# A change to a kernel

A Trainium2 kernel in raw Bass. Each change is traced through the code before it is run; then its result is given, and at the end why.

## The inputs

From the reference program:

~~~python
D_MODEL = 1024
BATCH = 1
SEQ = 256
DEPTH = 2
MEM_LEN = 256
HEAD_DIM = 64
EPS = 1e-6
A_WIDTH = D_MODEL // 2
A_HEADS = A_WIDTH // HEAD_DIM
MOBA_BLOCK = 256
MOBA_TOPK = 3
MOBA_QCHUNK = 64
B_HEADS = 4
B_VW = D_MODEL // 4
B_DV = B_VW // B_HEADS
B_DK = B_DV // 2
B_KW = B_HEADS * B_DK
GATE_RANK = 16
GATE_TEMP = 16.0
GLA_CHUNK = 64
M_WIDTH = D_MODEL // 4
M_HEADS = 4
M_DH = M_WIDTH // M_HEADS
IN_SPLITS = (A_WIDTH, A_WIDTH, A_WIDTH, A_WIDTH,
             B_KW, B_KW, B_VW, B_VW, GATE_RANK,
             M_WIDTH, M_WIDTH)
IN_PROJ = sum(IN_SPLITS)
DEPTH_2 = 1
HG_HEADS = 8
HG_KDIM = 128
HG_VDIM = 128
HG_CHUNK = 64
HG_WIDTH_K = HG_HEADS * HG_KDIM
HG_WIDTH_V = HG_HEADS * HG_VDIM
MLA_HEADS = 8
MLA_Q_RANK = 384
MLA_KV_RANK = 256
MLA_NOPE = 128
MLA_ROPE = 64
MLA_VDIM = 128
MLA_QK_DIM = MLA_NOPE + MLA_ROPE
ROPE_THETA = 10000.0
Q_BLOCK = 128
N_BRANCH = 2
IN_COLS = sum(IN_SPLITS_2)
N_GROUPS = 8
EXPERTS_PER_GROUP = 8
TOP_K_IN_GROUP = 2
EXPERT_FF = 512
def setup_inputs(seed=0):
    out = dict(first_inputs(seed))
    for name, value in second_inputs(seed + 1).items():
        if name != "x":
            out[name + "_2"] = value
    return out
def setup_inputs(seed=0):
    import zlib
    import numpy as np
    out = dict(_drawn_inputs(seed))
    spreads = {}
    factors = {'g_pre': 4.266,
     'g_q_moba': 3.509,
     'g_k_moba': 7.122,
     'g_gla_out': 5.162,
     'g_mem': 8.0,
     'g_q_mem': 8.0,
     'g_k_mem': 7.326,
     'attn_norm_w_2': 3.013,
     'hg_out_norm_w_2': 21.8,
     'mla_q_norm_w_2': 8.0,
     'mla_kv_norm_w_2': 8.0,
     'router_group_b_2': 32.232,
     'router_expert_b_2': 46.352,
     'final_norm_w_2': 8.084,
     'hg_lower_bound_2': 4.0,
     'ffn_norm_w_2': 8.0,
     'router_group_w_2': 4.666,
     'router_expert_w_2': 4.92,
     'expert_w1_2': 4.604,
     'expert_w3_2': 4.298,
     'expert_w2_2': 4.328}
    for name, (base, spread) in spreads.items():
        noise = np.random.default_rng([zlib.crc32(name.encode()), seed]).standard_normal(out[name].shape)
        drawn = base * np.exp(spread * noise) if base else spread * noise
        out[name] = __import__('jax').numpy.asarray(drawn.astype(out[name].dtype))
    for name, factor in factors.items():
        out[name] = (out[name] * factor).astype(out[name].dtype)
    return out
~~~

## The kernel

This version passes the check below. Parts that the changes do not touch are left out, as marked.

~~~python
from collections import deque
from contextlib import ExitStack, nullcontext
import concourse.bass as bass
from concourse import mybir
F32 = mybir.dt.float32
I32 = mybir.dt.int32
F32R = mybir.dt.float32r
ALU = mybir.AluOpType
ACTF = mybir.ActivationFunctionType
AXX = mybir.AxisListType.X
D = 1024
NE = 64
# ... lines 13 to 54 left out
    def mark(self, sem, *names):
        n = self.count[sem.name] = self.count.get(sem.name, 0) + 1
        self.newest = (sem, n)
        for k in names:
            if self.dry:
                assert k not in self.value, k
                self.value[k] = (sem, n)
            else:
                assert self.value[k] == (sem, n), k
        return sem
# ... lines 65 to 68 left out
    def at(self, *name):
        return (None, 0) if self.dry else self.value[name]
# ... lines 71 to 77 left out
    def wait_ge(self, sem, value):
        if sem is not None and self.met.get(sem.name, 0) < value:
            self.met[sem.name] = value
            self.e.wait_ge(sem, value)
class Nothing:
    def then_inc(self, sem, by):
        return self
# ... lines 85 to 143 left out
def order_of_work(uses):
# ... lines 145 to 147 left out
    P.ends = {}
    P.final = {}
    P.scores = {}
    P.logits = None
    parts = []
    for u, (kind, _, k, n, _) in enumerate(uses):
        if kind == "split":
            parts += [(u, q, n, None) for q in range(k)]
        elif kind == "pair":
            parts += [(u, q % 4, 512, h) for ks in (BY_TURN[1:] if uses[u - 1][0] == "pair" else BY_TURN[:1])
                      for h in range(2) for q in ks]
# ... lines 159 to 181 left out
    def prepare(ahead=NRW - 1):
# ... lines 183 to 190 left out
        if final[u] == cursor[0]:
            P.ends[u] = ("lo", p)
        cursor[0] += 1
        return True
    def take():
# ... lines 196 to 198 left out
        P.ends[u] = ("whole", u)
# ... lines 200 to 222 left out
    def turn(n, k2, done_key):
        B = get()
        add("turn", n, k2, B)
# ... lines 226 to 347 left out
    def layer(l):
        def there(k):
            return ("hT", l, k // 2 * 2) in done
        def projections():
            if l == 0:
                for k2 in range(0, 8, 2):
                    after(4 + k2 // 2, lambda k2=k2: turn("mem", k2, ("mT", k2)))
# ... lines 355 to 417 left out
        def outs():
# ... lines 419 to 424 left out
            for h, k in [(h, k) for ks in BY_TURN for h in range(2) for k in ks]:
# ... lines 426 to 429 left out
                if k == 3:
                    add("residual", l, h, bs[h])
                    put(*bs[h])
                    for k2 in (4 * h, 4 * h + 2):
                        after(1 + h + k2 % 4 // 2, lambda k2=k2: turn(l + 1, k2, ("hT", l + 1, k2)))
# ... lines 435 to 441 left out
    for k2 in range(0, 8, 2):
        turn(0, k2, ("hT", 0, k2))
        if k2 < 4:
# ... lines 445 to 451 left out
        B = get()
# ... lines 453 to 516 left out
        for half in range(2):
# ... lines 518 to 559 left out
    def hgrn():
        def unit(g, t):
            rings, DX, P0, P1 = {}, None, None, None
            for n in range(7):
# ... lines 564 to 579 left out
                if n == 5:
                    add("hg ends", g, t)
# ... lines 582 to 608 left out
        live, before = [], None
# ... lines 610 to 632 left out
    def gates():
        for half in range(2):
# ... lines 635 to 642 left out
        for k2 in range(0, 8, 2):
            after(3 + k2 // 2, lambda k2=k2: turn("oa", k2, ("oaT", k2)))
# ... lines 645 to 652 left out
        for half in range(2):
# ... lines 654 to 658 left out
    def softmaxes():
# ... lines 660 to 662 left out
        for k2 in range(0, 8, 2):
            after(3 + k2 // 2, lambda k2=k2: turn("om", k2, ("omT", k2)))
    run(gates(), softmaxes())
    add("end", "gates")
    def ends():
        for half in range(2):
# ... lines 669 to 672 left out
            for k2 in (4 * half, 4 * half + 2):
                after(3 + k2 % 4 // 2, lambda k2=k2: turn("y", k2, ("yT", k2)))
# ... lines 675 to 689 left out
        def logits():
            P.logits = get()
            add("logits", 0, P.logits)
        chain((1, step("parts", 0, 0)), (1, step("parts", 0, 1)))
        chain((1, turned), (2, logits))
# ... lines 695 to 697 left out
        A, B = get(), get()
# ... lines 699 to 702 left out
        add("logits", 4, P.logits)
        add("parts", 1, 1)
    run(ends())
# ... lines 706 to 708 left out
def program(nc, A, out, cap=CAP):
    with ExitStack() as ctx:
# ... lines 711 to 715 left out
        def rounded(name, kb, k, n):
            return nc.alloc_sbuf_tensor_at(name, [128, k, n], F32R, offset=at0 + int(kb * 1024))
# ... lines 718 to 728 left out
        hr = rounded("hT_hi", 120, 8, 256), rounded("hT_lo", 56, 8, 256)
        oar = rounded("oT_hi", 88, 8, 256), rounded("oT_lo", 176, 8, 256)
        RW = [(rounded(f"w_hi{i}", 32 + 4 * i, 1, 512), rounded(f"w_lo{i}", 34 + 4 * i, 1, 512)) for i in range(NRW)]
        os_ = [(rounded("oS_hi0", 159, 4, 256), rounded("oS_lo0", 68, 4, 256)),
               (rounded("oS_hi1", 108, 4, 256), rounded("oS_lo1", 163, 4, 256))]
        oG = mem(128, 2048).rearrange("p (t d) -> p t d", t=2)
        xk = oG
# ... lines 736 to 750 left out
        mTr = rounded("mT_hi", 64, 8, 256), rounded("mT_lo", 150, 8, 256)
# ... lines 752 to 779 left out
        qpT = mem(158, 1024).rearrange("p (j s) -> p j s", j=4)
        cqT = mem(162, 768).rearrange("p (k s) -> p k s", k=3)
        ckvT = mem(165, 512).rearrange("p (k s) -> p k s", k=2)
        kpT = mem(167, 256)
        sa = mem(64, 2048).rearrange("p (t d) -> p t d", t=2)
        sb_ = mem(72, 2048).rearrange("p (t d) -> p t d", t=2)
        y = mem(80, 2048).rearrange("p (t d) -> p t d", t=2)
        om = mem(168, 2048).rearrange("p (t d) -> p t d", t=2)
        Wr = cst[:, 1152:1728].rearrange("p (k e) -> p k e", k=8)
        fw = cst[:, 128:1152]
        XS = [mem(112 + 8 * i, 2048).rearrange("p (k c) -> p k c", k=8) for i in range(2)]
        OH = rounded("OH", 166, 2, 256)[:, :, :].rearrange("p t (e s) -> p t e s", e=8)
        OC = mem(168, 512).rearrange("p (t e s) -> p t e s", t=2, e=8)
        CT = [mem(170 + i, 256) for i in range(2)]
        H1s, H3s = mem(172, 512), mem(174, 512)
# ... lines 795 to 801 stand in the diff
        cov = mem(177.5, 128).rearrange("p (t e) -> p t e", t=2)
        Lg = mem(178, 144).rearrange("p (t e) -> p t e", t=2)
        tmp, pairs = mem(178.75, 128), mem(179.25, 128)
        reach = mem(200, 256).rearrange("p (t c) -> p t c", t=2)
        R = mem(201, 256)
        weighed = mem(104, 1024).rearrange("p (t c) -> p t c", t=2)
        dump = [mem(32 + 2 * i, 512) for i in range(4)]
        sm_at = [0]
        def sm(n):
            if sm_at[0] + n > 255:
                raise AssertionError("small is full")
            sm_at[0] += n
            return small[:, sm_at[0] - n:sm_at[0]]
        def t2(n):
            return sm(2 * n).rearrange("p (t e) -> p t e", t=2)
# ... lines 817 to 830 left out
        ends = sm(4)
# ... lines 832 to 849 left out
        act_moe = sem("act_moe")
# ... lines 851 to 857 left out
        plan = order_of_work(uses)
        book = Book()
        mark, at, ever = book.mark, book.at, book.ever
        NU = len(uses)
        def slot_of(u):
            s = 6 if u == NU - 1 else u % 2
            return slots[s][:, 0:uses[u][2] * uses[u][3]].rearrange("p (k n) -> p k n", k=uses[u][2])
        def columns(u, k, half):
            plane = slot_of(u)[:, k, :]
            if uses[u][0] == "fold":
                return in_runs(plane, 8)[:, :, 4 * half:4 * half + 4]
            return plane if half is None else plane[:, 512 * half:512 * half + 512]
        def landed(u, k=0):
            if u == 0:
                return s_first[k // 4], 16
# ... lines 873 to 879 stand in the diff
            k = 8 if m % 3 < 2 else 4
            return slots[RING[m % NR]].rearrange("p (k n) -> p k n", k=k)
        def expert_landed(m):
            s = RING[m % NR]
            return s_w[s], 16 * (EARLY[s] + m // NR + 1)
        def operand(lhs, k):
            if lhs[0] == "o":
                hi, lo = os_[k // 4]
                return hi[:, k % 4, :], lo[:, k % 4, :], ("T", lhs, k // 2 * 2)
            hi, lo = {"h": hr, "om": hr, "m": mTr, "oa": oar, "y": oar}[lhs[0]]
            return hi[:, k, :], lo[:, k, :], ("T", {"h": lhs[-1], "m": "mem"}.get(lhs[0], lhs[0]), k // 2 * 2)
        def turned(n, k2):
            pair = slice(k2, k2 + 2)
            if n in (0, 1, 2):
# ... lines 894 to 902 left out
            hi, lo = os_[k2 // 4]
            g = p(f"ggla{n[1]}")[:, 4:6] if k2 == 4 else None
            return oG, g, hi[:, k2 % 4:k2 % 4 + 2, :], lo[:, k2 % 4:k2 % 4 + 2, :]
# ... lines 906 to 913 left out
        def place(a, i, what):
            wid = 512 if a[0] == "mem" else 384
            nS, nP = (0, 3) if a[0] == "mem" else (2, 4)
            j = {"S": i % 2, "P": nS + i % nP, "T": nS + nP + i % 2}[what]
# ... lines 918 to 927 left out
        def tensor(e):
# ... lines 929 to 937 left out
            for kind, *s in plan.steps:
# ... lines 939 to 959 left out
                elif kind == "turn":
                    n, k2, B = s
                    src = turned(n, k2)[0]
                    w.wait_ge(s_id, 16)
                    if n == 0:
                        w.wait_ge(s_x[k2 // 4], 16)
                    elif n == "mem":
                        w.wait_ge(s_mem, 16)
                    elif n in (1, 2):
                        w.wait_ge(*at("new x", n - 1, k2 // 4, 0))
                        w.wait_ge(*at("new x", n - 1, k2 // 4, 1))
# ... lines 971 to 974 left out
                    elif n == "y":
                        w.wait_ge(*at("y", k2 // 4))
                    elif k2 == 4:
                        w.wait_ge(*at("ob", n[1], 1))
                    elif k2 == 6:
                        w.wait_ge(*at("fin", ("mem", n[1]), 3))
                    else:
                        w.wait_ge(*at("gated", n[1], k2))
                    room(B)
                    for k in range(2):
                        for t in range(2):
                            i = e.transpose(ps(B)[:, k * 256 + t * 128:k * 256 + t * 128 + 128],
                                            src[:, t, (k2 + k) * 128:(k2 + k) * 128 + 128], ident)
# ... lines 988 to 1002 left out
                elif kind == "scores":
                    a, i, B = s
                    r = slice(64 * (i % 2), 64 * (i % 2) + 64)
# ... lines 1006 to 1033 left out
                elif kind == "turn p":
                    a, i, B = s
                    P, _ = place(a, i, "P")
# ... lines 1037 to 1039 left out
                elif kind == "values":
                    a, i, B = s
                    T, _ = place(a, i, "T")
# ... lines 1043 to 1047 left out
                    for j, (t, c0, m) in enumerate(SEGS[a[0]]):
                        for kt in range(m // 128):
                            val = {"mem": mv_[a[-1] if a[0] == "mem" else 0], "moba": va, "mla": V}[a[0]]
                            o = e.matmul(ps(B)[:, j * dv:j * dv + dv], T[:, c0 + kt * 128:c0 + kt * 128 + 128],
# ... lines 1052 to 1089 left out
                elif kind == "gla out":
# ... lines 1091 to 1096 left out
                    for h in range(4):
                        hs, vs = slice(h * 128, h * 128 + 128), slice(h * 64, h * 64 + 64)
# ... lines 1099 to 1199 left out
                elif kind == "hg cross":
# ... lines 1201 to 1204 left out
                    for h4 in range(4):
                        hs = slice(h4 * 128, h4 * 128 + 128)
                        i = e.matmul(ps(CX)[:, hs], scr[4][:, hs], scr[5][:, hs], start=True, stop=True)
                    i.then_inc(mark(pe_lin, ("in", *CX)), 1)
                elif kind == "hg out":
# ... lines 1210 to 1216 left out
                    for h4 in range(4):
                        hs = slice(h4 * 128, h4 * 128 + 128)
                        vs = slice((4 * g + h4) * 128, (4 * g + h4) * 128 + 128)
# ... lines 1220 to 1223 left out
                elif kind == "turn x":
                    k0, A_, B = s
                    w.wait_ge(*at("used", plan.final["om",]))
                    room(A_)
                    room(B)
                    for t in range(2):
                        w.wait_ge(*at("new x", 2, k0 // 4, t))
                        for k in range(4):
                            i = e.transpose(ps((A_, B)[k // 2])[:, k % 2 * 256 + t * 128:k % 2 * 256 + t * 128 + 128],
                                            xk[:, t, (k0 + k) * 128:(k0 + k) * 128 + 128], ident)
                            if t and k % 2:
                                i.then_inc(mark(pe_turn, ("in", *(A_, B)[k // 2])), 1)
                elif kind == "logits":
# ... lines 1237 to 1240 left out
                    for k in range(k0, k0 + 4):
                        w.wait_ge(*at("T", 3, k // 2 * 2))
# ... lines 1243 to 1245 left out
                    i.then_inc(mark(pe_full, ("logits", k0)), 1)
# ... lines 1247 to 1262 left out
            def gather(g, n, k):
                B = first_banks[n % 4][:, 0:256] if g == 0 else B7[:, 256:512]
                if g == 0:
                    for half in range(2):
                        for t in range(2):
                            w.wait_ge(*at("glo", half, t))
                    w.wait_ge(*at("ranks out"))
                    if n >= 4:
                        w.wait_ge(*at("x", 0, FIRST[n - 4]))
                else:
                    w.wait_ge(*(at("x", g, k - 1) if k else at("r", g)))
                    w.wait_ge(*ever("ct", 8 * (g - 1) + k - 1))
                for t in range(2):
                    w.wait_ge(*at("oh", "g", g, t))
                    hot, ks = OH[:, t].rearrange("p e s -> p (e s)"), slice(k * 128, k * 128 + 128)
# ... lines 1278 to 1285 stand in the diff
                B = (B4, B5)[which]
                m = 3 * ex + which
                Wn, Xs = expert_slot(m), XS[ex // 8 % 2]
                w.wait_ge(*expert_landed(m))
                if ex:
                    w.wait_ge(*at("ys", ex - 1, which))
                for i in range(2):
                    for j in range(4):
                        k = 2 * j + i
                        w.wait_ge(*at("x", ex // 8, k))
                        o = e.matmul(B[32 * j:32 * j + 32, :], Xs[:, k, q:q + 32], Wn[:, k, :], start=i == 0, stop=i == 1)
                o.then_inc(mark(pe_moe, ("up", ex, which), ("expert", m)), 1)
            def combine(ex, h):
                w.wait_ge(*at("ct", ex))
                w.wait_ge(*at("ys", ex, h))
# ... lines 1301 to 1374 left out
            with e.If(over > 0):
                w.wait_ge(*at("out", 1, 0))
                w.wait_ge(*at("out", 1, 1))
                for i, B in enumerate((*acc[1], B4, B5)):
                    for k in range(2):
                        for t in range(2):
                            o = e.transpose(B[:, k * 256 + t * 128:k * 256 + t * 128 + 128],
                                            xk[:, t, (2 * i + k) * 128:(2 * i + k) * 128 + 128], ident)
# ... lines 1383 to 1412 left out
        def scalar(e):
# ... lines 1414 to 1423 left out
            def copy(o, i, scale=1.0):
                return e.activation(o, i, ACTF.Copy, scale=scale)
# ... lines 1426 to 1444 left out
            for kind, *s in plan.steps:
# ... lines 1446 to 1454 left out
                elif kind == "turn":
                    n, k2, B = s
                    w.wait_ge(s_pk, 16)
                    w.wait_ge(*at("in", *B))
                    _, gain, hi, lo = turned(n, k2)
                    if n == "oa":
                        phase("mixers")
                    elif n == "om":
                        w.wait_ge(*at("used", plan.final["h", 2]))
                    elif n == "y":
                        w.wait_ge(*at("used", plan.final["oa",]))
                    i = ps(B)[:, :].rearrange("p (k s) -> p k s", k=2)
                    if gain is None:
                        o = copy(hi, i)
                    else:
                        copy(hi[:, 0, :], i[:, 0, :], scale=gain[:, 0:1])
                        o = copy(hi[:, 1, :], i[:, 1, :], scale=gain[:, 1:2])
                    o.then_inc(mark(act_turned, ("Thi", n, k2)), 1)
                elif kind == "split":
                    q, = s
                    u, kp, n, half = plan.pieces[q]
# ... lines 1476 to 1482 left out
                    o = copy(hi, src, scale=p(gain)[:, kp:kp + 1] if gain else 1.0)
# ... lines 1484 to 1504 left out
                elif kind == "qkv out":
# ... lines 1506 to 1508 left out
                    for t in range(2):
                        o = copy(vb[:, t, :], ps(bs[1])[:, t * 256:t * 256 + 256], scale=R2[l][:, t:t + 1])
                    o.then_inc(mark(act_out, ("vb", l), ("outA", *bs[1])), 1)
                elif kind == "heads sq":
                    l, what, bs, sq = s
                    heads, n = HEADWISE[what]
                    if what == "mk":
                        w.wait_ge(*at("rstd", "row", "mem"))
                        for t in range(2):
                            w.wait_ge(*at("in", *bs[t]))
                            copy(mv_[l][:, t, :], ps(bs[t])[:, 256:512], scale=SS["mem"][:, t:t + 1]).then_inc(
# ... lines 1520 to 1540 left out
                elif kind == "va out":
                    l, bs = s
                    w.wait_ge(*at("rstd", "row", l))
                    for t in range(2):
                        w.wait_ge(*at("in", *bs[t]))
                        copy(va[:, t, :], ps(bs[t])[:, :], scale=SS[l][:, t:t + 1]).then_inc(
                            mark(act_out, ("V", "moba", l, t), ("outA", *bs[t])), 1)
                elif kind == "turn k":
# ... lines 1549 to 1554 left out
                    copy(dst[:, :, t * 128:t * 128 + 128], ps(B)[:, 0:n * 128].rearrange("p (j s) -> p j s", j=n),
                         scale=g8[what, l] if (what, l) in g8 else p(gain)).then_inc(mark(act_turned, ("qkT", what, l, t), ("outA", *B)), 1)
                elif kind == "exp":
# ... lines 1558 to 1569 left out
                    B = plan.scores[a, i]
# ... lines 1571 to 1574 left out
                elif kind == "turn p":
                    a, i, B = s
                    T, _ = place(a, i, "T")
# ... lines 1578 to 1580 left out
                    copy(T, ps(B)[:, 0:T.shape[1]]).then_inc(mark(act_prob, ("pc", a, i), ("outA", *B)), 1)
# ... lines 1582 to 1610 left out
                elif kind in ("gla collect", "hg collect"):
# ... lines 1612 to 1618 left out
                    for lev, j0, i0, n in regions():
                        o = copy(a3[j0:j0 + n, :, i0:i0 + n], p1[j0:j0 + n, :, i0:i0 + n])
                    o.then_inc(mark(act_lin, far, ("outA", *P1)), 1)
                elif kind == "gla cross":
                    l, CX = s
                    w.wait_ge(*at("in", *CX))
                    copy(attb[2], ps(CX)[:, :]).then_inc(mark(act_lin, ("ax", l), ("outA", *CX)), 1)
                elif kind == "hg cross":
# ... lines 1627 to 1629 left out
                    copy(scr[2], ps(CX)[:, :]).then_inc(mark(act_lin, ("ax2", g), ("outA", *CX)), 1)
# ... lines 1631 to 1642 left out
                elif kind == "sine":
                    i, = s
                    use(SILU)
                    w.wait_ge(*at("rr", i))
                    run((sinT, cosT)[i], rt[:, 128:192], ACTF.Sin).then_inc(mark(act_out, ("rope", i)), 1)
                elif kind == "residual":
                    l, half, bs = s
                    cs = slice(half * 512, half * 512 + 512)
                    for t in range(2):
                        w.wait_ge(*at("new x", l, half, t))
                        run(ntb[t] if l == 2 else oG[:, t, cs], (xk if l == 2 else x)[:, t, cs], ACTF.Square,
                            accum_out=squares[:, 2 * half + t:2 * half + t + 1]).then_inc(
                            mark(act_norm, ("squares", l, half, t)), 1)
                elif kind == "parts":
# ... lines 1657 to 1663 stand in the diff
                    w.wait_ge(*at("lb", "gap"))
                    run(lb[:, 0, :], lb[:, 0, :], ACTF.Sigmoid).then_inc(mark(act_out, ("lb", 0)), 1)
                elif kind == "f out":
                    half, bs, sq = s
                    use(SIGMOID)
                    w.wait_ge(*at("rstd", "row", 2))
                    for t in range(2):
                        w.wait_ge(*ever("F", *sq[t][0:2], sq[t][2] - 1))
                        w.wait_ge(*ever("FA", *sq[t][0:2], sq[t][2] - 1))
                        w.wait_ge(*at("in", *bs[t]))
                        run(sqb[sq[t][1]], ps(bs[t])[:, :], ACTF.Sigmoid, scale=SS[2][:, t:t + 1]).then_inc(
                            mark(act_out, ("f", half, t), ("outA", *bs[t])), 1)
                elif kind == "forget log":
                    half, t, sq = s
# ... lines 1678 to 1681 left out
                elif kind == "spread":
                    B, = s
                    w.wait_ge(*at("in", *B))
                    copy(spread, ps(B)[:, 0:256]).then_inc(mark(act_out, ("spread",), ("outA", *B)), 1)
                elif kind == "turn f":
                    half, t, nt, B = s
                    w.wait_ge(*at("in", *B))
                    copy(kT[:, half * 4:half * 4 + 4, t * 128:t * 128 + 128],
                         ps(B)[:, :].rearrange("p (j s) -> p j s", j=4)).then_inc(
                        mark(act_turned, ("kTd", half, t), ("outA", *B)), 1)
                elif kind == "i out":
                    half, bs = s
                    w.wait_ge(*at("r2", 2))
                    for t in range(2):
                        w.wait_ge(*at("in", *bs[t]))
                        copy(v[:, t, half * 512:half * 512 + 512], ps(bs[t])[:, :], scale=R2[2][:, t:t + 1]).then_inc(
# ... lines 1698 to 1717 left out
                elif kind == "turn ckv":
# ... lines 1719 to 1721 left out
                    copy(kpT[:, t * 128:t * 128 + 128], ps(B)[:, 256:384]).then_inc(
                        mark(act_turned, ("kp", t), ("outA", *B)), 1)
                elif kind == "qn":
# ... lines 1725 to 1728 left out
                    copy(qnT[:, half * 4 + h:half * 4 + h + 2, :].rearrange("p h s -> p (h s)"), ps(B)[:, :],
                         scale=192.0 ** -0.5).then_inc(mark(act_out, ("qn", half * 4 + h), ("outA", *B)), 1)
                elif kind == "turn qp":
                    half, t, nt, B = s
                    w.wait_ge(*at("in", *B))
                    copy(qpT[:, half * 2:half * 2 + 2, t * 128:t * 128 + 128],
                         ps(B)[:, 0:256].rearrange("p (j s) -> p j s", j=2), scale=192.0 ** -0.5).then_inc(
                        mark(act_turned, ("qp", half, t), ("outA", *B)), 1)
                elif kind == "kn":
                    u, h, B = s
                    w.wait_ge(*at("in", *B))
                    copy(knT[:, h:h + 2, :].rearrange("p h s -> p (h s)"), ps(B)[:, :]).then_inc(
                        mark(act_out, ("kn", h), ("outA", *B)), 1)
                elif kind == "mla v":
                    u, t, half, B = s
                    w.wait_ge(*at("in", *B))
                    copy(V[:, t, half * 512:half * 512 + 512], ps(B)[:, :]).then_inc(
# ... lines 1746 to 1767 left out
            run(gx, gx, ACTF.Exp).then_inc(mark(act_moe, ("gx exp",)), 1)
            w.wait_ge(*at("es"))
            run(es, es, ACTF.Exp).then_inc(mark(act_moe, ("es exp",)), 1)
            use(SILU)
            for ex in range(NE):
                w.wait_ge(*at("up", ex, 0))
                w.wait_ge(*ever("h turned", ex - 1, 0))
                copy(H1s.rearrange("p (j f) -> p j f", j=4), B4[:, :].rearrange("p (f j) -> p j f", j=4)).then_inc(
                    mark(act_moe, ("h", ex, 0)), 1)
                w.wait_ge(*at("h turned", ex, 0))
                w.wait_ge(*ever("hid", ex - 2))
                run(sil[ex % 2], B6[:, 0:128], ACTF.Silu).then_inc(mark(act_moe, ("sil", ex)), 1)
                if ex == NE - 1:
                    use(EXP_LN)
                for h in range(1 + (ex == NE - 1)):
                    w.wait_ge(*at("y", ex, h))
                    w.wait_ge(*ever("combined", ex - 1, h))
                    copy(Ys[:, 512 * h:512 * h + 512], (B4, B5)[h][:, :]).then_inc(mark(act_moe, ("ys", ex, h)), 1)
            for t, h in ((0, 0), (1, 0), (0, 1)):
                w.wait_ge(*at("y out", t, h))
                run(dump[t + 2 * h], x[:, t, 512 * h:512 * h + 512], ACTF.Square,
                    accum_out=ends[:, 2 * h + t:2 * h + t + 1]).then_inc(mark(act_norm, ("end squares", t, h)), 1)
            root("late", 2, "row", "end")
            w.wait_ge(*at("rstd", "row", "end"))
            for t in range(2):
                copy(done_[:, t, 0:512], weighed[:, t, :], scale=SS["end"][:, t:t + 1]).then_inc(mark(act_out, ("out", t, 0)), 1)
# ... lines 1794 to 1814 left out
        def vector(e):
            w = Waits(e)
            def copy(o, i):
                return e.tensor_copy(o, i)
            def tt(o, a, b, op):
                return e.tensor_tensor(o, a, b, op)
# ... lines 1821 to 1831 left out
            def mean(what, ss, n, *key, eps=None):
# ... lines 1833 to 1836 left out
                else:
                    each = width // eps.shape[1]
                    for t in range(eps.shape[1]):
                        part = slice(t * each, t * each + each)
                        o = ts(ms[:, part], ss[:, part], 1.0 / n, eps[:, t:t + 1], ALU.mult, ALU.add)
# ... lines 1842 to 1860 left out
            def rotate(src, dst, nh, t, *names, factor=None):
                cs = bc(cosT[:, t * 32:t * 32 + 32], 1, nh)
# ... lines 1863 to 1868 left out
                    return stt(o, a, factor, b, ALU.mult, ALU.mult)
                w.wait_ge(*at("rope", 0))
                w.wait_ge(*at("rope", 1))
                w.wait_ge(*book.newest)
                times(u, x1, cs).then_inc(mark(dve_out), 1)
                times(z, x2, sn).then_inc(mark(dve_out), 1)
                w.wait_ge(*book.newest)
                tt(dst[:, :, 0:32], u, z, ALU.subtract).then_inc(mark(dve_out), 1)
                w.wait_ge(*book.newest)
                times(u, x2, cs).then_inc(mark(dve_out), 1)
                times(z, x1, sn).then_inc(mark(dve_out), 1)
                w.wait_ge(*book.newest)
                tt(dst[:, :, 32:64], u, z, ALU.add).then_inc(mark(dve_out, *names), 1)
            def low(half, t):
                cs = slice(half * 512, half * 512 + 512)
# ... lines 1884 to 1890 stand in the diff
                    w.wait_ge(s_pk, 16)
                    for (what, l), o in g8.items():
                        i = ts(o, p(("gqa" if what == "q" else "gqm") + str(l)), 0.125, None, ALU.mult)
                    i.then_inc(mark(dve_out, ("prepared",)), 1)
                elif kind == "stats sum":
                    n, = s
                    ss = SS[n]
                    if n in (1, 2):
                        for half in range(2):
                            w.wait_ge(*at("squares", n - 1, half, 1))
                        tt(ss, squares[:, 0:2], squares[:, 2:4], ALU.add).then_inc(mark(dve_norm), 1)
                    else:
                        src = x if n == 0 else memx
                        for arrived in (s_x if n == 0 else [s_mem]):
# ... lines 1905 to 1920 left out
                elif kind == "turn":
                    n, k2, B = s
                    i = ps(B)[:, :].rearrange("p (k s) -> p k s", k=2)
                    _, gain, hi, lo = turned(n, k2)
                    w.wait_ge(s_pk, 16)
                    w.wait_ge(*at("Thi", n, k2))
                    if gain is None:
                        o = tt(lo, i, hi.bitcast(F32), ALU.subtract)
                    else:
                        stt(lo[:, 0, :], i[:, 0, :], gain[:, 0:1], hi[:, 0, :].bitcast(F32), ALU.mult, ALU.subtract)
                        o = stt(lo[:, 1, :], i[:, 1, :], gain[:, 1:2], hi[:, 1, :].bitcast(F32), ALU.mult, ALU.subtract)
                    o.then_inc(mark(dve_turned, ("T", n, k2), ("outV", *B)), 1)
                elif kind == "split":
                    q, = s
                    u, kp, n, part = plan.pieces[q]
                    hi, lo = (o[:, 0, 0:n] for o in RW[q % NRW])
                    w.wait_ge(*at("hi", q))
                    src, gain = columns(u, kp, part), uses[u][4]
                    if uses[u][0] == "fold":
                        o = tt(in_runs(lo, 4), src, in_runs(hi.bitcast(F32), 4), ALU.subtract)
                    elif gain:
                        o = stt(lo, src, p(gain)[:, kp:kp + 1], hi.bitcast(F32), ALU.mult, ALU.subtract)
                    else:
                        o = tt(lo, src, hi.bitcast(F32), ALU.subtract)
                    o.then_inc(mark(dve_lo, ("lo", q)), 1)
                elif kind == "gb out":
                    l, bs = s
                    w.wait_ge(*at("in", *bs[1]))
                    copy(rbT[0:16, :], ps(bs[1])[0:16, 0:256]).then_inc(mark(dve_out, ("rb", l), ("outV", *bs[1])), 1)
# ... lines 1950 to 1960 left out
                elif kind == "decay end":
# ... lines 1962 to 1964 left out
                    stt(lfb.rearrange("p t c -> p (t c)"), z, 0.0, az, ALU.min, ALU.subtract).then_inc(
                        mark(dve_out, ("lf", l), ("F", *sq[0]), ("F", *sq[1])), 1)
                elif kind == "qkv out":
# ... lines 1968 to 1970 left out
                    copy(kbT, ps(bs[0])[:, 256:512]).then_inc(mark(dve_out, ("kb", l)), 1)
# ... lines 1972 to 2039 left out
                elif kind == "gate a":
                    l, k0 = s
                    cs = slice(k0 * 128, k0 * 128 + 256)
# ... lines 2043 to 2045 left out
                    tt(oG[:, :, cs], oG[:, :, cs], ga[:, :, cs], ALU.mult).then_inc(mark(dve_prob, ("gated", l, k0)), 1)
# ... lines 2047 to 2069 left out
                elif kind == "hg ends":
# ... lines 2071 to 2127 left out
                elif kind == "angles":
                    w.wait_ge(s_cst, 32)
                    copy(pf, posi[:, :]).then_inc(mark(dve_out), 1)
# ... lines 2131 to 2134 left out
                elif kind == "turns":
# ... lines 2136 to 2144 left out
                    ts(nn, nn, 12582912.0, None, ALU.subtract).then_inc(mark(dve_out), 1)
# ... lines 2146 to 2158 left out
                elif kind == "residual":
                    l, half, bs = s
                    for t in range(2):
                        o, i = x[:, t, half * 512:half * 512 + 512], ps(bs[t])[:, :]
                        w.wait_ge(*at("in", *bs[t]))
                        if l == 2:
                            w.wait_ge(*at("order", t))
                            o, i = xk[:, t, half * 512:half * 512 + 512].rearrange("p (k c) -> p k c", k=4), by_place(i, 4)
# ... lines 2167 to 2169 left out
                elif kind == "order":
# ... lines 2171 to 2173 left out
                    for k in (0, 2, 4, 6):
                        w.wait_ge(*at("T", "oa", k))
                    copy(xk[:, t, :].rearrange("p (k c) -> p k c", k=8), by_place(x[:, t, :], 8)).then_inc(
# ... lines 2177 to 2180 left out
                elif kind in ("turn x", "take x"):
                    k0, B = s[0:2]
                    k2 = k0 + 2 * (kind == "take x")
                    w.wait_ge(*at("in", *B))
                    tt(hT[:, k2:k2 + 2, :], ps(B)[:, :].rearrange("p (k s) -> p k s", k=2), bc(p("gffn")[:, k2:k2 + 2], 2, 256),
                       ALU.mult).then_inc(mark(dve_turned, ("T", 3, k2), ("outV", *B)), 1)
# ... lines 2187 to 2193 left out
                elif kind == "bounds":
                    w.wait_ge(s_lb, 16)
                    tt(lb[:, 0, :], lb[:, 0, :], lb[:, 1, :], ALU.subtract).then_inc(mark(dve_out, ("lb", "gap")), 1)
                    w.wait_ge(*at("lb", 0))
                    ts(lb[:, 1, :], lb[:, 0, :], -1.0, 1.0, ALU.mult, ALU.add).then_inc(mark(dve_out, ("lb", 1)), 1)
                elif kind == "forget":
                    half, t, sq, nt = s
                    f, cs = sqb[sq[1]], slice(half * 512, half * 512 + 512)
                    w.wait_ge(*at("f", half, t))
                    w.wait_ge(*at("lb", 1))
                    tt(f, f, lb[:, 1, cs], ALU.mult).then_inc(mark(dve_out), 1)
                    w.wait_ge(*book.newest)
                    tt(f, f, lb[:, 0, cs], ALU.add).then_inc(mark(dve_out, ("fg", half, t)), 1)
# ... lines 2207 to 2228 left out
                elif kind == "c norm":
# ... lines 2230 to 2238 left out
                    if what == "ckv":
                        for t in range(2):
# ... lines 2241 to 2244 left out
                            copy(kr[:, 64:128], kr[:, 0:64]).then_inc(mark(dve_out, ("nckv", t)), 1)
# ... lines 2246 to 2260 left out
                elif kind == "hg gated":
                    half, sq = s
                    cs = slice(half * 512, half * 512 + 512)
                    for t in range(2):
# ... lines 2265 to 2267 left out
                        tt(oG[:, t, cs], sqb[sq[t][1]], oG[:, t, cs], ALU.mult).then_inc(mark(dve_out, ("F", *sq[t]), *names), 1)
                elif kind == "branch a":
                    half, bs = s
                    phase("mixers")
                    for t in range(2):
                        w.wait_ge(*at("in", *bs[t]))
                        w.wait_ge(*at("sa", t, half))
                        cs = slice(half * 512, half * 512 + 512)
                        tt(y[:, t, cs], ps(bs[t])[:, :], sa[:, t, cs], ALU.mult).then_inc(
                            mark(dve_out, ("ya", t, half), ("outV", *bs[t])), 1)
                elif kind == "branch b":
                    half, bs = s
                    cs = slice(half * 512, half * 512 + 512)
                    for t in range(2):
                        w.wait_ge(*at("in", *bs[t]))
                        w.wait_ge(*at("sb", t, half))
                        tt(sb_[:, t, cs], sb_[:, t, cs], ps(bs[t])[:, :], ALU.mult).then_inc(mark(dve_out, ("outV", *bs[t])), 1)
                        w.wait_ge(*book.newest)
                        tt(y[:, t, cs], y[:, t, cs], sb_[:, t, cs], ALU.add).then_inc(
# ... lines 2287 to 2292 left out
            for t in range(2):
                o = stt(Lg[:, t, :], ps(plan.logits)[:, t * 128:t * 128 + 72], SS[3][:, t:t + 1], p("rbias"), ALU.mult, ALU.add)
            o.then_inc(mark(dve_route), 1)
            def preceding(v8, o):
                d4 = pairs.rearrange("p (t e f) -> p t e f", t=2, e=8)
                w.wait_ge(*book.newest)
                tt(d4, bc(v8, 2, 8), bc(v8, 3, 8), ALU.subtract).then_inc(mark(dve_route), 1)
# ... lines 2300 to 2331 left out
            def scales(g):
                B = banks[3][:, 0:256] if g == 0 else B7[:, 256:512]
                w.wait_ge(*at("in r", g))
                copy(R, B).then_inc(mark(dve_moe, ("r", g)), 1)
# ... lines 2336 to 2358 left out
            tt(gx, gl, bc(gmx, 2, 8), ALU.subtract).then_inc(mark(dve_route, ("gx",)), 1)
            tt(es, es, bc(emx, 2, 8), ALU.subtract).then_inc(mark(dve_route, ("es",)), 1)
# ... lines 2361 to 2390 left out
            for m in range(NE):
# ... lines 2392 to 2394 left out
                copy(H3s.rearrange("p (j f) -> p j f", j=4), B5[:, :].rearrange("p (f j) -> p j f", j=4)).then_inc(
                    mark(dve_moe, ("h", m, 1)), 1)
                if m == 1:
# ... lines 2398 to 2403 left out
                    copy(flagi[:, :], fl[0:1, 1:2]).then_inc(mark(dve_moe, ("flag",)), 1)
# ... lines 2405 to 2410 left out
                if g < 7:
# ... lines 2412 to 2417 left out
                    copy(Ys[:, 512:1024], B5[:, :]).then_inc(mark(dve_moe, ("ys", m, 1)), 1)
                w.wait_ge(*at("in ct", m))
                w.wait_ge(*ever("combined", m - 2, 1))
                copy(CT[m % 2], B7[:, 0:256]).then_inc(mark(dve_moe, ("ct", m)), 1)
                if g < 7 and m % 8 == 7:
                    weighted(g + 1)
                if g == 7 and m < NE - 1:
                    w.wait_ge(*at("y", m, 1))
                    w.wait_ge(*ever("combined", m - 1, 1))
                    copy(Ys[:, 512:1024], B5[:, :]).then_inc(mark(dve_moe, ("ys", m, 1)), 1)
# ... lines 2428 to 2431 left out
            for h in range(2):
                for t in range(2):
                    w.wait_ge(*at("sum", t, h))
                    tt(in_runs(x[:, t, h * 512:h * 512 + 512], 8),
                       xk[:, t, :].rearrange("p (k c) -> p c k", k=8)[:, 64 * h:64 * h + 64, :],
# ... lines 2437 to 2440 left out
            e.tensor_tensor_reduce(dump[3], x[:, 1, 512:1024], x[:, 1, 512:1024], 1.0, 0.0, ALU.mult, ALU.add,
                                   ends[:, 3:4]).then_inc(mark(dve_norm, ("end squares", 1, 1)), 1)
            for t, h in ((0, 0), (1, 0), (0, 1), (1, 1)):
                w.wait_ge(*at("end squares", t, h))
            tt(SS["end"], ends[:, 0:2], ends[:, 2:4], ALU.add).then_inc(mark(dve_norm), 1)
# ... lines 2446 to 2454 left out
            with e.If(over > 0):
# ... lines 2456 to 2460 left out
                for n in range(2 * NE):
# ... lines 2462 to 2470 left out
                    copy(Ys[:, 0:512], B6[:, :]).then_inc(fv_turned, 1)
# ... lines 2472 to 2494 left out
        def sync(e):
            w = Waits(e)
            def phase(n):
                for q in ("pe", "act", "dve"):
                    w.wait_ge(*at("end", n, q))
            def weights(u):
                if u == 0:
                    for h in range(2):
                        e.dma_start(slot_of(u)[:, 4 * h:4 * h + 4, :], uses[u][1][:, 4 * h:4 * h + 4, :]).then_inc(s_first[h], 16)
                    return
                if u == NU - 1:
                    phase("gates")
                elif u >= 2:
                    w.wait_ge(*at(*plan.ends[u - 2]))
                e.dma_start(slot_of(u), uses[u][1]).then_inc(landed(u)[0], 16)
# ... lines 2510 to 2525 stand in the diff
                src = src.rearrange("(p k) n -> p k n", k=k)
                if m == 3 * NE - 1:
                    for h in range(2):
                        cs = slice(h * 512, h * 512 + 512)
                        e.dma_start(expert_slot(m)[:, :, cs], src[:, :, cs]).then_inc(s_last[h], 16)
                else:
                    e.dma_start(expert_slot(m), src).then_inc(s_w[RING[m % NR]], 16)
            e.dma_start(cst[:, 0:128], A["cst"][:, 0:128]).then_inc(s_id, 16)
            for h in range(2):
                cs = slice(h * 512, h * 512 + 512)
                e.dma_start(x[:, :, cs], A["x"].rearrange("a (t p) d -> p (a t) d", p=128)[:, :, cs]).then_inc(s_x[h], 16)
                if h == 0:
                    e.dma_start(pk, A["pk"]).then_inc(s_pk, 16)
            weights(0)
# ... lines 2540 to 2545 left out
            for u in (*range(2, NU - 2), NU - 1, NU - 2):
# ... lines 2547 to 2555 left out
            for t in range(2):
                for h in range(2):
                    cs = slice(h * 512, h * 512 + 512)
                    w.wait_ge(*at("out", t, h))
                    e.dma_start(out[0, t * 128:t * 128 + 128, cs], done_[:, t, cs]).then_inc(s_out, 16)
# ... lines 2561 to 2614 left out
    half = np.arange(32, dtype=np.float32) / np.float32(32)
# ... lines 2616 to 2619 left out
def pack(i):
# ... lines 2621 to 2624 left out
    def cols(g, k):
        return np.asarray(g).reshape(k, 128).T
# ... lines 2627 to 2647 left out
def kernel(**inputs):
# ... lines 2649 to 2656 left out
    given["pos"] = np.ascontiguousarray(np.asarray(inputs["positions_2"]).reshape(2, 128).T)
# ... lines 2658 to 2663 left out
~~~

## The check

Each version is built for the chip and then run in the instruction-level simulator with its race detector on. The run must end, and the outputs must be finite and agree with the reference within bounds. A version can fail by a data race, a semaphore race, a deadlock, NaN or inf, wrong values, a read of memory that it has not written, or a refusal by the build. The simulator fills memory that was never written with NaN and refuses most reads of bytes that still belong to an earlier tile. The race detector takes semaphore waits and drains, with what follows from them, as order. Queue order serves between TensorE's matmuls and transposes, except in the row-tile case below; on another engine it does not order a compute instruction's write after an earlier compute instruction's read, whatever the distance. It also counts as data races, when nothing orders them, two engines on one PSUM bank and 32-partition quadrant, reads included; two matmuls from different row tiles of one tiling mode into one bank and quadrant; and two Pool instructions in which different Q7 cores both read or both write the same 16 partitions, the cores being counted from each operand's start partition. A wait on an engine's compute instruction covers its earlier compute instructions. Most reads of SBUF or PSUM bytes last written under another tensor's name are refused, padding included.

## Change 1, to the kernel above

~~~diff
--- before.py
+++ after.py
@@ -795,7 +795,8 @@
         hid = [mem(202, 128), mem(202.5, 128)]
         sil = [mem(203, 128), mem(203.5, 128)]
         Ys = mem(180, 1024)
-        ghi, glo = rounded("g_hi", 184, 2, 1024), rounded("g_lo", 192, 2, 1024)
+        ghi = rounded("g_hi0", 180, 2, 512), rounded("g_hi1", 168, 2, 512)
+        glo = rounded("g_lo0", 172, 2, 512), rounded("g_lo1", 120, 2, 512)
         Cw = mem(176, 128).rearrange("p (t e) -> p t e", t=2)
         Sel = mem(176.5, 128).rearrange("p (t e) -> p t e", t=2)
         rk = mem(177, 128).rearrange("p (t e) -> p t e", t=2)
@@ -873,7 +874,7 @@
             if u == NU - 1:
                 return s_w[6], 16
             return s_w[u % 2], 16 * ((u + 1) // 2)
-        RING = [7, 1 - NU % 2, 4, NU % 2, 6, 2, 3, 5, 8]
+        RING = [7, 8, 1 - NU % 2, 4, 5, NU % 2, 6, 2, 3]
         NR = len(RING)
         EARLY = [len(range(2, NU - 1, 2)), len(range(1, NU - 1, 2)), 0, 0, 0, 0, 1, 0, 0]
         def expert_slot(m):
@@ -1278,8 +1279,9 @@
                     if g:
                         i = e.matmul(B, xk[:, t, ks], hot.bitcast(F32), start=t == 0, stop=t == 1)
                     else:
-                        e.matmul(B, ghi[:, t, ks], hot, start=t == 0, stop=False)
-                        i = e.matmul(B, glo[:, t, ks], hot, start=False, stop=t == 1)
+                        part = slice(k % 4 * 128, k % 4 * 128 + 128)
+                        e.matmul(B, ghi[k // 4][:, t, part], hot, start=t == 0, stop=False)
+                        i = e.matmul(B, glo[k // 4][:, t, part], hot, start=False, stop=t == 1)
                 i.then_inc(mark(pe_x, ("in x", g, k)), 1)
             def up(ex, which):
                 q = ex % 8 * 32
@@ -1657,7 +1659,7 @@
                     half, t = s
                     cs = slice(half * 512, half * 512 + 512)
                     w.wait_ge(*at("new x", 2, half, t))
-                    copy(ghi[:, t, cs], xk[:, t, cs]).then_inc(mark(act_moe, ("ghi", half, t)), 1)
+                    copy(ghi[half][:, t, :], xk[:, t, cs]).then_inc(mark(act_moe, ("ghi", half, t)), 1)
                 elif kind == "mean x":
                     root("late", 2, "row", 3)
                 elif kind == "bounds":
@@ -1884,7 +1886,9 @@
                 w.wait_ge(*at("order", t))
                 w.wait_ge(*at("new x", 2, half, t))
                 w.wait_ge(*at("ghi", half, t))
-                tt(glo[:, t, cs], xk[:, t, cs], ghi[:, t, cs].bitcast(F32), ALU.subtract).then_inc(
+                if half:
+                    w.wait_ge(*at("logits", 0))
+                tt(glo[half][:, t, :], xk[:, t, cs], ghi[half][:, t, :].bitcast(F32), ALU.subtract).then_inc(
                     mark(dve_route, ("glo", half, t)), 1)
             for kind, *s in plan.steps:
                 if kind == "prepare":
@@ -2510,16 +2514,17 @@
             def expert(m):
                 ex, which = divmod(m, 3)
                 src = A[("expert_w1_2", "expert_w3_2", "expert_w2_2")[which]][0, ex]
-                if m == 0:
+                if m < 2:
                     phase("gates")
-                elif m == 2:
+                elif m == 3:
                     w.wait_ge(*at("y", 1))
-                elif m < 5:
-                    w.wait_ge(*at(*plan.ends[(NU - 3, None, NU - 2, NU - 1)[m - 1]]))
-                elif m < 8:
+                elif m == 4:
+                    for k2 in range(0, 8, 2):
+                        w.wait_ge(*at("T", "y", k2))
+                elif m < 7:
+                    w.wait_ge(*at(*plan.ends[(NU - 3, None, None, NU - 2, NU - 1)[m - 2]]))
+                elif m < NR:
                     w.wait_ge(*at("used", len(plan.pieces) - 1))
-                elif m == 8:
-                    w.wait_ge(*at("in x", 0, 7))
                 else:
                     w.wait_ge(*at("expert", m - NR))
                 k = 8 if which < 2 else 4
~~~

### Trace

1. The hunks, in order.
   - Allocation: `ghi` becomes g_hi0 at 180 and g_hi1 at 168; `glo` becomes g_lo0 at 172 and g_lo1 at 120. Each is 2 x 512 x 4 B = 4 KiB. Formerly they took 184..192 and 192..200.
   - RING becomes [7, 8, 1-NU%2, 4, 5, NU%2, 6, 2, 3].
   - `gather`, group 0: the index is split into `k // 4` and `k % 4`.
   - Scalar "parts": writes `ghi[half][:, t, :]`.
   - Vector `low`: writes `glo[half]`, with an added wait on ("logits", 0) for half 1.
   - Sync `expert`: the first-use waits are renumbered. Slot 8 goes after phase gates, and slot 5 after ("T", "y", k2).

2. Index arithmetic in the gather. k=0 uses part 0 of columns 0:128; k=3 uses 384:512 of part 0; k=4 uses 0:128 of part 1; k=7 uses 384:512 of part 1. The writers put xk columns 512*half.. into part `half`. Shapes are [128, 512] on both sides, and dtypes stay F32R with `.bitcast(F32)` in the subtraction. `B` is 256 wide and so is `hot`. These operands are legal and the values match.

3. RING against waits.
   - m=0 takes slot 7 and m=1 takes slot 8, both after `phase("gates")`.
   - m=2 takes 1-NU%2: tuple index 0, NU-3. The old m=1 used the same pair.
   - m=3 takes slot 4 with ("y", 1), as the old m=2 did.
   - m=4 takes slot 5, now with T y.
   - m=5 takes NU%2: index 3, NU-2. m=6 takes slot 6: index 4, NU-1. Both as before.
   - m=7 and m=8 take slots 2 and 3, after the last piece is used.
   - m=9 waits for ("expert", 0), slot 7 again.

   EARLY is indexed by slot, so `16 * (EARLY[s] + m // NR + 1)` is unaffected by the permutation: slot 6 still counts its one early load. The only slots whose release condition moved are 8 and 5.

4. Slot 8. Its old wait `at("in x", 0, 7)` matches the end of reads of the old g_hi/g_lo, 184..200. Those tensors have left that range, so only earlier tenants matter. The lines naming slots and the mixer buffers are left out, so nothing more is shown either way.

5. g_lo1 at 120..124. hT_hi and XS[1] also start at 120. Can `low(1, t)` overwrite hT planes still being read for the logits? ("logits", 0) is marked after k 0..3. If hT starts at 120, planes 0..3 are exactly 4 KiB, 120..124, and logits 4 reads only planes 4..7. The added wait closes that. Deadlock is the next question: PE needs ("T", 3, 0) and ("T", 3, 2), which come from the plan's first turned pair, and `logits()` is chained before `add("parts", 1, 1)`. No printed line puts a need of logits 0 behind the half-1 low part. XS[1] is filled from gather(1), which PE issues after gather(0) has read g_lo1.

6. g_hi1 (168..172) and g_lo0 (172..176) lie on `om`, 168..176. The writes follow ("new x", 2, half, t). The residual waits on a PE mark that comes after the om transposes, and a wait on an engine's compute instruction covers its earlier compute instructions. Against later tenants: H1s (172) is written after ("up", 0, 0), and `up` waits for all eight ("x", 0, k), so gather(0) is over. H3s and CT also belong to the expert loop. OC at 168 for group 0 is written in lines left out, so it stays unproved.

7. g_hi0 at 180..184. Ys shares it, but its first write follows ("y", 0, 0), hence gather(0). Another tenant is `rounded("oT_lo", 176, 8, 256)`: 8 planes of 1 KiB, 176..184, so planes 4..7 are 180..184. `operand` maps "y" to `oar`, so oT_lo planes 4..7 hold the low parts of yT for k=4..7, the stationary data of the last projection. Both output halves need every k.

8. When is g_hi0 written? The scalar waits only on `at("new x", 2, half, t)` with half 0, then does `copy(ghi[half][:, t, :], xk[:, t, cs])`. ("new x", 2, 0, t) comes from the vector residual, which waits on `at("in", *bs[t])`, the half-0 banks alone. Do half 1's matmuls come earlier on PE? The plan chains `step("parts", 0, 0)` and `step("parts", 0, 1)`, and in a second chain `turned` and `logits`, counted in pieces, to be slotted between further work. The second turn, logits 4 and parts 1 follow separately. That arrangement makes sense only if half-1 pieces remain after half 0's residual. Even in an interleaved order, half 0's last k would be marked before half 1's matching matmul. Those pieces read yT low planes up to 7. No wait makes the scalar copy follow them, since the PE mark waited for is earlier than they are. The old address, 184..192, was clear of oT_lo. The piece order itself is in lines left out, but the chaining supports this reading. This is a write over operands that are still to be read.

9. Slot 5 after ("T", "y", k2). Those marks say that y has been transposed and that yT has been written into `oar`. They release y (80..88) but start the life of yT at oT_hi, 88..96. Where is slot 5? The list is left out, so the place is inferred. A slot holds 8 x 512 x 4 B = 16 KiB. Slot 4 is released by ("y", 1), which fits sa and sb at 64..80. The three slots formerly released by the last piece fit 32..48 and 48..64 (the RW ring and what follows) and 80..96 (y with oT_hi). Under any labelling of those three, a late use in the last projection is needed: RW operands are read until the end, and yT high likewise. T y precedes most of those matmuls. The DMA of expert 4 would then overwrite live operands with no ordering, a second conflict, dependent on the inferred map.

10. Waits available to sync for m=4: the queue has passed ("y", 1) and NU-3's end, both before the final pieces are used. Issue on that queue gives no later PE order. The Trainium skill's DMA page ("DMA: Bandwidth & Descriptors") says any semaphore wait happens on the issuing sequencer before dispatch, so nothing holds the transfer once T y is met.

11. Weighing. Indices, semaphore counts and the g_lo1 wait hold. The first fault by time is probably the expert-4 transfer into a region still feeding the last projection. The one resting on printed addresses is g_hi0 over oT_lo planes 4..7, written after half 0's residual while half 1's matmuls still read. A refused read under another name, or wrong sums, could follow from the same overlap, but the unordered pair itself is what the race detector should report. The forecast is a data race, held back from certainty by the unseen slot list and piece order.

Verdict before the run: it fails with a data race (chance of passing: 19 in 100).

### Result

The version read memory that it had not written, or went out of bounds.

~~~text
RuntimeError: Attempt to read data for sbuf tensor oT_lo_52 (id: 12) accessed memory that's potentially conflicting with
  - g_hi0_72 (line 717, 
~~~

## Trying a fix

Steps 7 and 8 found this fault: g_hi0_72 is the 180..184 part, and the refused read of oT_lo_52 is a last-projection operand. Line 717, where the message is cut, likely belongs to the allocation. Step 9's release likely overwrites yT's high half too, so it also needs the last use.

~~~diff
--- before.py
+++ after.py
@@ -796,5 +796,5 @@
         sil = [mem(203, 128), mem(203.5, 128)]
         Ys = mem(180, 1024)
-        ghi = rounded("g_hi0", 180, 2, 512), rounded("g_hi1", 168, 2, 512)
+        ghi = rounded("g_hi0", 168, 2, 512), rounded("g_hi1", 180, 2, 512)
         glo = rounded("g_lo0", 172, 2, 512), rounded("g_lo1", 120, 2, 512)
         Cw = mem(176, 128).rearrange("p (t e) -> p t e", t=2)
@@ -1660,4 +1660,6 @@
                     cs = slice(half * 512, half * 512 + 512)
                     w.wait_ge(*at("new x", 2, half, t))
+                    if half:
+                        w.wait_ge(*at("used", len(plan.pieces) - 1))
                     copy(ghi[half][:, t, :], xk[:, t, cs]).then_inc(mark(act_moe, ("ghi", half, t)), 1)
                 elif kind == "mean x":
@@ -2520,6 +2522,5 @@
                     w.wait_ge(*at("y", 1))
                 elif m == 4:
-                    for k2 in range(0, 8, 2):
-                        w.wait_ge(*at("T", "y", k2))
+                    w.wait_ge(*at("used", len(plan.pieces) - 1))
                 elif m < 7:
                     w.wait_ge(*at(*plan.ends[(NU - 3, None, None, NU - 2, NU - 1)[m - 2]]))
~~~

Half 0's high part now takes 168..172, free once om is transposed. Half 1's takes 180..184 and is written only after the last piece is used, when no split should remain, so a deadlock is unlikely. Expert 4 waits for the same use. The main risks are hidden: a group-0 write of OC over 168..170 before the gather, and slot 8 released at gates over another tenant. They keep the forecast only moderately good. Chance of passing: 62 in 100.

The patched version passed the check.

The run confirms that the new places and waits build and pass together; the patched version was not run on a chip. Exchanging the two high parts takes half 0's write off `oT_lo`, which removes the reported conflict. The order added before half 1's copy may be more than needed: that copy already follows ("new x", 2, 1, t). For t=0 that mark need not cover the matmuls of t=1, and the lines that would settle it are left out. Expert 4's wait rests on a guessed slot map and gives up slot 5's earlier release, with experts 5 and 6 queued behind it.

## Why change 1 failed

The rule that decides the case is the check's: most reads of bytes last written under another tensor's name are refused. Before the change the rounded copies lay at 184 to 200, clear of yT's low planes, so no order between the scalar copy and the last projection's reads of those planes was needed.

A chip would be harmed too: where the copy lands before the read, the bytes would hold rounded x instead of yT's low part, and the engines, which the Trainium skill's architecture page calls independent processors, would run on to wrong sums.

The trace in hindsight. Steps 7 and 8 found the cause. The miss is in step 11: "the unordered pair itself is what the race detector should report". Step 8 had already placed the scalar write between half 0's residual and the remaining half-1 reads; here waits keep that order (the copy's mark, the vector's `low` and ("T", 3, 0), then logits 0), so the next read of the overwritten `oT_lo` planes meets foreign bytes and is refused. Step 11 mentioned that refusal and ranked it below the race.

Step 11 also put the expert-4 transfer first in time. Steps 9 and 10 rest on an inferred address for slot 5, and no run shows that fault. The patched version waits for the last piece there, so its pass does not settle whether the early release was wrong.

Step 6 let the "in" mark after the om transposes cover 168 to 176. The patched version keeps that ground, with g_hi0 at 168. Step 6 also left a group-0 write of OC unproved; the passing run reported no conflict there.

To carry over. When a buffer moves onto an operand that may still be read, compare the first write of each of its parts with the operand's last read, and where waits order the write before a remaining read and the two are tensors of different names, expect a refused read under another name rather than a race report.
